# A change to a kernel

A Trainium2 kernel in Tile. Each change is traced through the code before it is run; then its result is given, and at the end why.

## The inputs

From the reference program:

~~~python
D_MODEL = 1024
BATCH = 1
SEQ = 1024
DEPTH = 1
N_META = 16
GRID_W = 64
HEAD_DIM = 128
N_Q_HEADS = 8
N_KV_HEADS = 2
Q_GROUP = N_Q_HEADS // N_KV_HEADS
Q_WIDTH = N_Q_HEADS * HEAD_DIM
KV_WIDTH = N_KV_HEADS * HEAD_DIM
RNN_WIDTH = D_MODEL
RNN_BLOCKS = 8
RNN_BLOCK = RNN_WIDTH // RNN_BLOCKS
CONV_W = 4
CONV_PAD_L = CONV_W // 2
CONV_PAD_R = CONV_W - 1 - CONV_PAD_L
RG_C = 8.0
ROPE_THETA = 10000.0
ROPE_AXIS_DIM = HEAD_DIM // 2
ROPE_PAIRS = ROPE_AXIS_DIM // 2
Q_BLOCK = 128
D_FF = ((8 * D_MODEL + 3 * 256 - 1) // (3 * 256)) * 256
IN_WIDTH = Q_WIDTH + 2 * KV_WIDTH + 2 * RNN_WIDTH + 2 * D_MODEL
EPS = 1e-6
kernel_name = 'hybrid_rglru_axial_gqa_encoder_block'
_drawn_inputs = setup_inputs
def setup_inputs(seed: int = 0) -> dict:
    key = jax.random.key(seed)
    ks = jax.random.split(key, 20)
    f32 = jnp.float32
    def nrm(k, shape, fan_in):
        return jax.random.normal(k, shape, f32) * (fan_in ** -0.5)
    x = jax.random.normal(ks[0], (BATCH, SEQ, D_MODEL), f32)
    meta_tokens = jax.random.normal(ks[1], (N_META, D_MODEL), f32)
    norm1_g = 1.0 + 0.05 * jax.random.normal(ks[2], (DEPTH, D_MODEL), f32)
    w_in = nrm(ks[3], (DEPTH, D_MODEL, IN_WIDTH), D_MODEL)
    conv_w = nrm(ks[4], (DEPTH, CONV_W, RNN_WIDTH), CONV_W)
    conv_b = 0.02 * jax.random.normal(ks[5], (DEPTH, RNN_WIDTH), f32)
    rg_wa = nrm(ks[6], (DEPTH, 2, RNN_BLOCKS, RNN_BLOCK, RNN_BLOCK), RNN_BLOCK)
    rg_ba = 0.02 * jax.random.normal(ks[7], (DEPTH, 2, RNN_WIDTH), f32)
    rg_wx = nrm(ks[8], (DEPTH, 2, RNN_BLOCKS, RNN_BLOCK, RNN_BLOCK), RNN_BLOCK)
    rg_bx = 0.02 * jax.random.normal(ks[9], (DEPTH, 2, RNN_WIDTH), f32)
    a_c = jax.random.uniform(ks[10], (DEPTH, 2, RNN_WIDTH), f32, 0.9, 0.999)
    s = a_c ** (1.0 / RG_C)
    rg_lambda = jnp.log(s) - jnp.log1p(-s)
    q_norm_g = 1.0 + 0.05 * jax.random.normal(ks[11], (DEPTH, HEAD_DIM), f32)
    k_norm_g = 1.0 + 0.05 * jax.random.normal(ks[12], (DEPTH, HEAD_DIM), f32)
    w_out = nrm(ks[13], (DEPTH, D_MODEL, D_MODEL), D_MODEL)
    norm2_g = 1.0 + 0.05 * jax.random.normal(ks[14], (DEPTH, D_MODEL), f32)
    w_ffn_in = nrm(ks[15], (DEPTH, D_MODEL, 2 * D_FF), D_MODEL)
    w_ffn_out = nrm(ks[16], (DEPTH, D_FF, D_MODEL), D_FF)
    return {'x': x, 'meta_tokens': meta_tokens, 'norm1_g': norm1_g, 'w_in': w_in,
            'conv_w': conv_w, 'conv_b': conv_b, 'rg_wa': rg_wa, 'rg_ba': rg_ba,
            'rg_wx': rg_wx, 'rg_bx': rg_bx, 'rg_lambda': rg_lambda,
            'q_norm_g': q_norm_g, 'k_norm_g': k_norm_g, 'w_out': w_out,
            'norm2_g': norm2_g, 'w_ffn_in': w_ffn_in, 'w_ffn_out': w_ffn_out}
def setup_inputs(seed=0):
    import zlib
    import numpy as np
    out = dict(_drawn_inputs(seed))
    spreads = {}
    factors = {'meta_tokens': 2.69, 'rg_ba': 41.979, 'rg_bx': 27.751, 'q_norm_g': 8.0, 'k_norm_g': 8.0}
    for name, (base, spread) in spreads.items():
        noise = np.random.default_rng([zlib.crc32(name.encode()), seed]).standard_normal(out[name].shape)
        drawn = base * np.exp(spread * noise) if base else spread * noise
        out[name] = __import__('jax').numpy.asarray(drawn.astype(out[name].dtype))
    for name, factor in factors.items():
        out[name] = (out[name] * factor).astype(out[name].dtype)
    return out
~~~

## The kernel

This version passes the check below.

~~~python
import math
from contextlib import ExitStack
import concourse.bass as bass
import concourse.tile as tile
from concourse import mybir
from concourse._compat import with_exitstack
F32 = mybir.dt.float32
F32R = mybir.dt.float32r
F16 = mybir.dt.float16
BF16 = mybir.dt.bfloat16
AF = mybir.ActivationFunctionType
ALU = mybir.AluOpType
AX = mybir.AxisListType
ENG = mybir.EngineType
PSUM = bass.MemoryType.PSUM
D = 1024
T = 1024
NM = 16
NK = T + NM
HD = 128
NH = 8
NKV = 2
NB = 8
DFF = 2816
NF = DFF // 128
EPS = 1e-6
C0 = NM + 512
PG = 4 * C0
KPAD = 1152
COL_Q, COL_K, COL_XR, COL_GR, COL_GA, COL_GM = 0, 1024, 1536, 2560, 3584, 4608
N_PAGES = 15
@with_exitstack
def tile_hybrid_encoder_block(
    ctx: ExitStack,
    tc: tile.TileContext,
    x: bass.AP,
    meta_tokens: bass.AP,
    norm1_g: bass.AP,
    w_in: bass.AP,
    conv_w: bass.AP,
    conv_b: bass.AP,
    rg_wa: bass.AP,
    rg_ba: bass.AP,
    rg_wx: bass.AP,
    rg_bx: bass.AP,
    rg_lambda: bass.AP,
    q_norm_g: bass.AP,
    k_norm_g: bass.AP,
    w_out: bass.AP,
    norm2_g: bass.AP,
    w_ffn_in: bass.AP,
    w_ffn_out: bass.AP,
    ident_in: bass.AP,
    cos_in: bass.AP,
    sin_in: bass.AP,
    out: bass.AP,
):
    nc = tc.nc
    V, S, G, PE, SP = nc.vector, nc.scalar, nc.gpsimd, nc.tensor, nc.sync
    x = x[0]
    out = out[0]
    w_in = w_in[0]
    w_out = w_out[0]
    w_ffn_in = w_ffn_in[0]
    w_ffn_out = w_ffn_out[0]
    dram = ctx.enter_context(tc.tile_pool(name="dram", bufs=1, space=bass.MemoryType.DRAM))
    const = ctx.enter_context(tc.tile_pool(name="const", bufs=1))
    pages = ctx.enter_context(tc.tile_pool(name="pages", bufs=N_PAGES))
    small = ctx.enter_context(tc.tile_pool(name="small", bufs=4))
    rawp = ctx.enter_context(tc.tile_pool(name="rawp", bufs=3))
    def page(shape, dtype, name):
        return pages.tile(shape, dtype, tag="pg", name=name)
    def raw_tile(shape):
        return rawp.tile(shape, F32, tag="raw", name="raw")
    def f32(ap):
        return ap.bitcast(F32)
    def split(src, hi, lo):
        S.activation(out=hi, in_=src, func=AF.Copy)
        V.tensor_tensor(out=lo, in0=src, in1=f32(hi), op=ALU.subtract)
    def mm3(ps, terms):
        n = len(terms)
        for k, (lh, ll, rh, rl) in enumerate(terms):
            PE.matmul(out=ps, lhsT=lh, rhs=rh, start=(k == 0), stop=False)
            PE.matmul(out=ps, lhsT=lh, rhs=rl, start=False, stop=False)
            PE.matmul(out=ps, lhsT=ll, rhs=rh, start=False, stop=(k == n - 1))
    ident = const.tile([128, 128], F32, name="ident")
    SP.dma_start(out=ident, in_=ident_in)
    q_d = [dram.tile([2, HD, T], F32, name=f"q_d{h}") for h in range(NH)]
    rm_d = [dram.tile([128, T], F32, name=f"rm_d{b}") for b in range(NB)]
    mix_d = [dram.tile([2, 4, 128, T], F32, name=f"mix_d{kh}") for kh in range(2)]
    def rstd(sq_sum, n, count, tag, scale=1.0):
        k = sq_sum.shape[1]
        v, sd, r, e = (small.tile([128, 4], F32, tag=tag + nm, name=tag + nm)[:n, :k] for nm in ("v", "s", "r", "e"))
        V.tensor_scalar(out=v, in0=sq_sum, scalar1=1.0 / count, scalar2=EPS, op0=ALU.mult, op1=ALU.add)
        S.activation(out=sd, in_=v, func=AF.Sqrt)
        V.reciprocal(out=r, in_=sd)
        V.tensor_tensor(out=e, in0=r, in1=r, op=ALU.mult)
        V.tensor_tensor(out=e, in0=e, in1=v, op=ALU.mult)
        V.tensor_scalar(out=e, in0=e, scalar1=-0.5 * scale, scalar2=1.5 * scale, op0=ALU.mult, op1=ALU.add)
        V.tensor_tensor(out=r, in0=r, in1=e, op=ALU.mult)
        return r
    def norm_rows(rows, n, gain, y):
        ss = small.tile([128, 1], F32, name="ss")
        S.activation(out=y, in_=rows, func=AF.Square, accum_out=ss[:n])
        r = rstd(ss[:n], n, D, "n")
        V.scalar_tensor_tensor(out=y, in0=rows, scalar=r, in1=gain[:n], op0=ALU.mult, op1=ALU.mult)
    def real(c):
        return NM if c == 0 else 0
    kv_pool = tc.tile_pool(name="kv", bufs=1)
    kvp = kv_pool.__enter__()
    kT = kvp.tile([128, 2, NKV, NK], F32R, name="kT")
    vt = kvp.tile([128, 9, 2, NKV * HD], F16, name="vt")
    undo = kvp.tile([128, 1], F32, name="undo")
    X = [[[None, None], [None, None]], [[None, None], [None, None]]]
    for hl in range(2):
        for kh in range(2):
            X[hl][kh][0] = page([128, 4, C0], F32R, f"xn{hl}{kh}0")
            X[hl][kh][1] = page([128, 4, 512], F32R, f"xn{hl}{kh}1")
    def xs(hl, kk, c, a, b):
        return X[hl][kk // 4][c][:, kk % 4, a:b]
    psp = tc.tile_pool(name="ps0", bufs=1, space=PSUM)
    ps0 = psp.__enter__()
    def bank0(name):
        tag, bufs = ("bs", 2) if name in ("xT", "gate") else ("bk", 6)
        return ps0.tile([128, 512], F32, tag=tag, bufs=bufs, name=name)
    def load_block(col):
        raw = raw_tile([128, 8, 128])
        SP.dma_start(out=raw, in_=w_in[:, col:col + 128].rearrange("(k p) c -> p k c", p=128))
        w = page([128, 2, 8, 128], F32R, "wblk")
        split(raw, w[:, 0], w[:, 1])
        return w
    def feat_project(ps, w, c, a, b):
        mm3(ps, [(w[:, 0, kk], w[:, 1, kk], xs(0, kk, c, a, b), xs(1, kk, c, a, b)) for kk in range(8)])
    REAL = [(0, NM, C0, 0), (1, 0, 512, 512)]
    ALL = [(0, 0, C0 // 2, 0), (0, C0 // 2, C0, C0 // 2), (1, 0, 512, C0)]
    def project(name, w, chunks):
        for c, a, e, o in chunks:
            ps = bank0(name)
            feat_project(ps[:, 0:e - a], w, c, a, e)
            yield ps[:, 0:e - a], o, e - a
    p1a_pool = tc.tile_pool(name="p1a", bufs=2)
    pa = p1a_pool.__enter__()
    g1b = pa.tile([128, D], F32, bufs=1, name="g1b")
    qgb = pa.tile([128, HD], F32, bufs=1, name="qgb")
    kgb = pa.tile([128, HD], F32, bufs=1, name="kgb")
    rope = page([128, 2, 8, HD], F32, "rope")
    cosT, sinT = rope[:, 0], rope[:, 1]
    vm = pa.tile([128, NKV * HD], F32, bufs=1, name="vm")
    xt = {}
    slots = []
    def load_x(t):
        if not slots:
            p = page([128, 2, D], F32, "xp")
            slots.extend([p[:, 0], p[:, 1]])
        d = slots.pop(0)
        if t == "m":
            xt[t] = d[:NM]
            SP.dma_start(out=xt[t], in_=meta_tokens)
        else:
            xt[t] = d
            SP.dma_start(out=d, in_=x[128 * t:128 * t + 128])
    def load_group(col):
        gp = []
        for j in range(4):
            raw = raw_tile([128, 2, 512])
            SP.dma_start(out=raw, in_=w_in[256 * j:256 * j + 256, col:col + 512].rearrange("(k p) c -> p k c", p=128))
            w = page([128, 2, 2, 512], F32R, "wgrp")
            split(raw, w[:, :, 0], w[:, :, 1])
            gp.append(w)
        return gp
    def emit_norm(t):
        n, c, o = (NM, 0, 0) if t == "m" else (128, t // 4, real(t // 4) + 128 * (t % 4))
        rows = xt.pop(t)
        y = pa.tile([128, D], F32, name="y")
        norm_rows(rows, n, g1b, y[:n])
        for kh in range(2):
            ps = bank0("xT")
            for k in range(4):
                PE.transpose(out=ps[:, n * k:n * k + n], in_=y[:n, 512 * kh + 128 * k:512 * kh + 128 * k + 128], identity=ident[:n, :n])
            src = ps[:, 0:4 * n].rearrange("p (k t) -> p k t", k=4)
            split(src, X[0][kh][c][:, :, o:o + n], X[1][kh][c][:, :, o:o + n])
    def nat_project(ps, w, c, o):
        mm3(ps, [(xs(0, kk, c, o, o + 128), xs(1, kk, c, o, o + 128), w[kk // 2][:, kk % 2, 0], w[kk // 2][:, kk % 2, 1]) for kk in range(8)])
    def swap_terms(dst, src, sn, nh):
        s4 = src.rearrange("p h (a f i) -> p h a f i", a=2, f=2)
        d4 = dst.rearrange("p h (a f i) -> p h a f i", a=2, f=2)
        n4 = sn.rearrange("p (a f i) -> p a f i", a=2, f=2)
        for f in range(2):
            V.tensor_tensor(
                out=d4[:, :, :, f], in0=s4[:, :, :, 1 - f],
                in1=n4[:, :, f].unsqueeze(1).to_broadcast([128, nh, 2, 32]), op=ALU.mult,
            )
    def head_norm_rope(ps, n, nh, gain, t, scale):
        src = ps.rearrange("p (h d) -> p h d", h=nh)
        sq = pa.tile([128, HD], F32, name="sq")
        ss = small.tile([128, 4], F32, name="hs")
        for h in range(nh):
            S.activation(out=sq[:n], in_=src[:, h], func=AF.Square, accum_out=ss[:n, h:h + 1])
        r = rstd(ss[:n, :nh], n, HD, "h", scale)
        qn = pa.tile([128, 4, HD], F32, bufs=3, name="qn")
        for h in range(nh):
            V.scalar_tensor_tensor(out=qn[:n, h], in0=src[:, h], scalar=r[:, h:h + 1], in1=gain[:n], op0=ALU.mult, op1=ALU.mult)
        if t == "m":
            return qn
        qs = pa.tile([128, 4, HD], F32, name="qs")
        swap_terms(qs[:, :nh], qn[:, :nh], sinT[:, t], nh)
        V.tensor_tensor(out=qn[:, :nh], in0=qn[:, :nh], in1=cosT[:, t].unsqueeze(1).to_broadcast([128, nh, HD]), op=ALU.mult)
        V.tensor_tensor(out=qn[:, :nh], in0=qn[:, :nh], in1=qs[:, :nh], op=ALU.add)
        return qn
    def emit_kv(t, w):
        c, o, n = (0, 0, NM) if t == "m" else (t // 4, real(t // 4) + 128 * (t % 4), 128)
        ps = bank0("kvps")
        nat_project(ps, w, c, o)
        if t == "m":
            S.activation(out=vm[:NM], in_=ps[:NM, 256:512], func=AF.Copy)
        else:
            S.activation(out=vf[:, t], in_=ps[:, 256:512], func=AF.Copy)
        return head_norm_rope(ps[:n, 0:256], n, NKV, kgb, t, 1.0)
    def emit_kT(t, kn):
        n, o = (NM, T) if t == "m" else (128, 128 * t)
        ps = bank0("kTps")
        for h in range(NKV):
            PE.transpose(out=ps[:, n * h:n * h + n], in_=kn[:n, h], identity=ident[:n, :n])
        split(ps[:, 0:NKV * n].rearrange("p (h t) -> p h t", h=NKV), kT[:, 0, :, o:o + n], kT[:, 1, :, o:o + n])
    def emit_q(t, w):
        ps = bank0("qps")
        nat_project(ps, w, t // 4, real(t // 4) + 128 * (t % 4))
        return head_norm_rope(ps, 128, 4, qgb, t, HD ** -0.5)
    def emit_qT(t, g, qn):
        ps = bank0("qTps")
        for h in range(4):
            PE.transpose(out=ps[:, 128 * h:128 * h + 128], in_=qn[:, h], identity=ident)
        st = pa.tile([128, 2, 4, 128], F32R, name="qst")
        split(ps.rearrange("p (h t) -> p h t", h=4), st[:, 0], st[:, 1])
        for h in range(4):
            SP.dma_start(out=q_d[4 * g + h][:, :, 128 * t:128 * t + 128].rearrange("l d t -> d l t"), in_=f32(st[:, :, h]))
    load_x(0)
    SP.dma_start(out=g1b, in_=norm1_g.to_broadcast([128, D]))
    wkv = load_group(COL_K)
    load_x("m")
    load_x(1)
    SP.dma_start(out=kgb, in_=k_norm_g.to_broadcast([128, HD]))
    SP.dma_start(out=cosT, in_=cos_in)
    SP.dma_start(out=sinT, in_=sin_in)
    SP.dma_start(out=qgb, in_=q_norm_g.to_broadcast([128, HD]))
    vf = pa.tile([128, 8, NKV * HD], F32, bufs=1, name="vf")
    emit_norm(0)
    emit_norm("m")
    emit_norm(1)
    ready = []
    def flush(lag):
        while len(ready) > lag:
            fn, *a = ready.pop(0)
            fn(*a)
    for t in list(range(8)) + ["m"]:
        if t != "m" and t + 2 < 8:
            load_x(t + 2)
            emit_norm(t + 2)
        ready.append((emit_kT, t, emit_kv(t, wkv)))
        flush(2)
    rows = pa.tile([88, 128], F32, bufs=1, name="rows")
    SP.dma_start(out=rows[0:16], in_=rg_ba[0].rearrange("r (b c) -> (r b) c", c=128))
    SP.dma_start(out=rows[16:32], in_=rg_bx[0].rearrange("r (b c) -> (r b) c", c=128))
    SP.dma_start(out=rows[32:48], in_=rg_lambda[0].rearrange("r (b c) -> (r b) c", c=128))
    SP.dma_start(out=rows[48:80], in_=conv_w[0].rearrange("j (b c) -> (j b) c", c=128))
    SP.dma_start(out=rows[80:88], in_=conv_b.rearrange("o (b c) -> (o b) c", c=128))
    cst = const.tile([128, 88], F32, name="cst")
    cL = const.tile([128, 16], F32, name="cL")
    ncL = const.tile([128, 16], F32, name="ncL")
    def emit_consts():
        ps = bank0("cps")
        PE.transpose(out=ps[:, 0:88], in_=rows, identity=ident[:88, :88])
        V.tensor_copy(out=cst, in_=ps[:, 0:88])
        lam = cst[:, 32:48]
        ng = const.tile([128, 16], F32, name="ng")
        z = const.tile([128, 16], F32, name="z")
        w = const.tile([128, 16], F32, name="lw")
        w2 = const.tile([128, 16], F32, name="lw2")
        acc = const.tile([128, 16], F32, name="lacc")
        V.tensor_scalar(out=ng, in0=lam, scalar1=-1.0, scalar2=None, op0=ALU.mult)
        V.tensor_tensor(out=z, in0=lam, in1=ng, op=ALU.min)
        S.activation(out=z, in_=z, func=AF.Exp)
        V.tensor_scalar(out=w, in0=z, scalar1=2.0, scalar2=None, op0=ALU.add)
        V.reciprocal(out=w, in_=w)
        V.tensor_tensor(out=w, in0=w, in1=z, op=ALU.mult)
        V.tensor_tensor(out=w2, in0=w, in1=w, op=ALU.mult)
        V.tensor_scalar(out=acc, in0=w2, scalar1=1.0 / 17, scalar2=1.0 / 15, op0=ALU.mult, op1=ALU.add)
        for k in (13, 11, 9, 7, 5, 3, 1):
            V.tensor_tensor(out=acc, in0=acc, in1=w2, op=ALU.mult)
            V.tensor_scalar(out=acc, in0=acc, scalar1=1.0 / k, scalar2=None, op0=ALU.add)
        V.tensor_tensor(out=acc, in0=acc, in1=w, op=ALU.mult)
        V.tensor_scalar(out=ng, in0=ng, scalar1=0.0, scalar2=None, op0=ALU.max)
        V.scalar_tensor_tensor(out=acc, in0=acc, scalar=2.0, in1=ng, op0=ALU.mult, op1=ALU.add)
        V.tensor_scalar(out=cL, in0=acc, scalar1=8.0, scalar2=None, op0=ALU.mult)
        V.tensor_scalar(out=ncL, in0=acc, scalar1=-8.0, scalar2=None, op0=ALU.mult)
    def emit_v():
        mx = small.tile([128, 2], F32, bufs=1, name="mx")
        V.memset(mx, 0.0)
        V.tensor_reduce(out=mx[:, 0:1], in_=vf, axis=AX.XY, op=ALU.max, apply_absolute_value=True)
        V.tensor_reduce(out=mx[:NM, 1:2], in_=vm[:NM], axis=AX.X, op=ALU.max, apply_absolute_value=True)
        m1 = small.tile([128, 1], F32, bufs=1, name="m1")
        V.tensor_tensor(out=m1, in0=mx[:, 0:1], in1=mx[:, 1:2], op=ALU.max)
        ma = small.tile([128, 1], F32, bufs=1, name="ma")
        G.partition_all_reduce(ma, m1, 128, bass.bass_isa.ReduceOp.absmax)
        V.tensor_scalar(out=ma, in0=ma, scalar1=1e-30, scalar2=None, op0=ALU.max)
        V.tensor_scalar(out=undo, in0=ma, scalar1=2.0 ** -28, scalar2=None, op0=ALU.mult)
        V.tensor_scalar(out=m1, in0=ma, scalar1=2.0 ** -14, scalar2=None, op0=ALU.mult)
        vsc = small.tile([128, 1], F32, bufs=1, name="vsc")
        V.reciprocal(out=vsc, in_=m1)
        V.memset(vt[:, 8], 0.0)
        for dst, src, n in ((vt[:, 0:8], vf, 128), (vt[:NM, 8:9], vm[:NM].unsqueeze(1), NM)):
            S.activation(out=dst[:, :, 0], in_=src, func=AF.Copy, scale=vsc[:n])
            V.scalar_tensor_tensor(out=dst[:, :, 1], in0=src, scalar=vsc[:n], in1=dst[:, :, 0], op0=ALU.mult, op1=ALU.subtract)
    for g in range(2):
        wq = load_group(COL_Q + 512 * g)
        for t in range(8):
            ready.append((emit_qT, t, g, emit_q(t, wq)))
            flush(2)
        if g == 0:
            emit_v()
    emit_consts()
    cols = [c + 128 * b for b in range(NB) for c in (COL_XR, COL_GM, COL_GR)] + [COL_GA]
    loaded = []
    def next_block():
        while cols and len(loaded) < 3:
            loaded.append(load_block(cols.pop(0)))
        return loaded.pop(0)
    xr0 = list(project("xr", next_block(), ALL))
    flush(0)
    p1a_pool.__exit__(None, None, None)
    p1b_pool = tc.tile_pool(name="p1b", bufs=1, reuse_waits="tile")
    pb = p1b_pool.__enter__()
    def load_gates(b):
        raw = pb.tile([128, 2, 2, 128], F32, name="graw")
        SP.dma_start(out=raw[:, :, 0], in_=rg_wa[0][:, b].rearrange("r c d -> c r d"))
        SP.dma_start(out=raw[:, :, 1], in_=rg_wx[0][:, b].rearrange("r c d -> c r d"))
        w = pb.tile([128, 2, 2, 2, 128], F32R, name="gw")
        split(raw, w[:, 0], w[:, 1])
        return w
    def xr_project(b, parts):
        xp = pb.tile([128, NK + 3], F32, name="xrp")
        G.memset(xp[:, 0:2], 0.0)
        G.memset(xp[:, NK + 2:NK + 3], 0.0)
        for ps, o, n in parts:
            S.activation(out=xp[:, 2 + o:2 + o + n], in_=ps, func=AF.Copy)
        xc = pb.tile([128, NK], F32, bufs=2, name="xc")
        S.activation(out=xc, in_=xp[:, 0:NK], func=AF.Identity, scale=cst[:, 48 + b:49 + b], bias=cst[:, 80 + b:81 + b])
        for j in range(1, 4):
            V.scalar_tensor_tensor(
                out=xc, in0=xp[:, j:j + NK], scalar=cst[:, 48 + 8 * j + b:49 + 8 * j + b], in1=xc, op0=ALU.mult, op1=ALU.add,
            )
        xh = pb.tile([128, 2, NK], F32R, name="xch")
        split(xc, xh[:, 0], xh[:, 1])
        return xc, xh
    def gm_project(b, w):
        sg = pb.tile([128, T], F32, name="sg")
        for ps, o, n in project("gm", w, REAL):
            S.activation(out=sg[:, o:o + n], in_=ps, func=AF.Sigmoid)
        return sg
    def gr_project(b, w, sg, tg):
        for ps, o, n in project("gr", w, REAL):
            t = tg[:, o:o + n]
            S.activation(out=t, in_=ps, func=AF.Square)
            V.tensor_scalar(out=t, in0=t, scalar1=0.044715, scalar2=1.0, op0=ALU.mult, op1=ALU.add)
            V.tensor_tensor(out=t, in0=t, in1=ps, op=ALU.mult)
            S.activation(out=t, in_=t, func=AF.Tanh, scale=math.sqrt(2.0 / math.pi))
            V.scalar_tensor_tensor(out=t, in0=t, scalar=1.0, in1=ps, op0=ALU.add, op1=ALU.mult)
            V.scalar_tensor_tensor(out=t, in0=t, scalar=0.5, in1=sg[:, o:o + n], op0=ALU.mult, op1=ALU.mult)
            yield
    def gates(b, gw, xh):
        ri = []
        for r in range(2):
            p = page([128, 2, NK], F32, "ri")
            ri.append(p)
            for kind in range(2):
                wh, wl = gw[:, 0, r, kind], gw[:, 1, r, kind]
                bias = cst[:, 16 * kind + 8 * r + b:16 * kind + 8 * r + b + 1]
                for c, a, e, o in ALL if r == 0 else REAL:
                    ps = bank0("gate")[:, 0:e - a]
                    a = o if r == 0 else NM + o
                    e = a + ps.shape[1]
                    mm3(ps, [(wh, wl, xh[:, 0, a:e], xh[:, 1, a:e])])
                    S.activation(out=p[:, kind, a:e], in_=ps, func=AF.Sigmoid, bias=bias)
        return ri
    def decays(b, ri, xc):
        aa = []
        for r in range(2):
            p = ri[r]
            lo = 0 if r == 0 else NM
            q = page([128, 2, NK], F32, "aa")
            aa.append(q)
            rr, ii = p[:, 0, lo:NK], p[:, 1, lo:NK]
            a1, a2 = q[:, 0, lo:NK], q[:, 1, lo:NK]
            cc = slice(8 * r + b, 8 * r + b + 1)
            S.activation(out=a1, in_=rr, func=AF.Exp, scale=ncL[:, cc])
            S.activation(out=a2, in_=a1, func=AF.Square)
            S.activation(out=rr, in_=rr, func=AF.Tanh, scale=cL[:, cc])
            V.scalar_tensor_tensor(out=rr, in0=a2, scalar=1.0, in1=rr, op0=ALU.add, op1=ALU.mult)
            V.tensor_tensor(out=ii, in0=ii, in1=xc[:, lo:NK], op=ALU.mult)
        return aa
    def scans(b, ri, aa, tg):
        for r in range(2):
            rr = ri[r][:, 0, (0 if r == 0 else NM):NK]
            S.activation(out=rr, in_=rr, func=AF.Sqrt)
        for r in range(2):
            p, q = ri[r], aa[r]
            lo = 0 if r == 0 else NM
            rr, ii, a1 = p[:, 0, lo:NK], p[:, 1, lo:NK], q[:, 0, lo:NK]
            V.tensor_tensor(out=ii, in0=ii, in1=rr, op=ALU.mult)
            if r:
                rr, ii, a1 = rr[:, ::-1], ii[:, ::-1], a1[:, ::-1]
            V.tensor_tensor_scan(out=rr, data0=a1, data1=ii, initial=0.0, op0=ALU.mult, op1=ALU.add)
        hf, hb = ri[0][:, 0, NM:NK], ri[1][:, 0, NM:NK]
        V.tensor_tensor(out=hf, in0=hf, in1=hb, op=ALU.add)
        V.tensor_tensor(out=hf, in0=hf, in1=tg, op=ALU.mult)
        SP.dma_start(out=rm_d[b], in_=hf)
    gw = load_gates(0)
    conv = xr_project(0, xr0)
    for b in range(NB):
        sg = gm_project(b, next_block())
        tg = pb.tile([128, T], F32, name="tg")
        gr = gr_project(b, next_block(), sg, tg)
        next(gr)
        ri = gates(b, gw, conv[1])
        w = next_block()
        if b + 1 < NB:
            gw = load_gates(b + 1)
        next(gr)
        aa = decays(b, ri, conv[0])
        if b + 1 < NB:
            conv = xr_project(b + 1, project("xr", w, ALL))
        scans(b, ri, aa, tg)
    w_ga = w
    def load_head(h):
        q = page([128, 2, T], F32R, "qh")
        G.dma_start(out=q, in_=q_d[h].rearrange("l d t -> d l t"))
        return q
    p1b_pool.__exit__(None, None, None)
    psp.__exit__(None, None, None)
    p2_pool = tc.tile_pool(name="p2", bufs=2, reuse_waits="tile")
    p2 = p2_pool.__enter__()
    psp = tc.tile_pool(name="ps2", bufs=1, space=PSUM, reuse_waits="tile")
    ps2 = psp.__enter__()
    SB = [ps2.tile([128, 3, 512], F32, name=f"S{i}") for i in range(2)]
    KC = 348
    for s in SB:
        V.memset(s[:, 2, NK - 2 * KC:KC], -1e30)
    PP = [p2.tile([128, 2, KPAD], F16, bufs=1, name=f"PP{i}") for i in range(3)]
    for p in PP:
        G.memset(p[:, :, NK:KPAD], 0.0)
    n_tile = [0]
    PT = {}
    def emit_scores(h, i, q):
        kv = h // 4
        n = n_tile[0]
        n_tile[0] += 1
        s = SB[n % 2]
        pair = PP[n % 3]
        for j in range(3):
            a, e = KC * j, min(KC * j + KC, NK)
            qs = slice(128 * i, 128 * i + 128)
            mm3(s[:, j, 0:e - a], [(q[:, 0, qs], q[:, 1, qs], kT[:, 0, kv, a:e], kT[:, 1, kv, a:e])])
        nm = small.tile([128, 1], F32, name="nm")
        V.tensor_reduce(out=nm, in_=s[:, :, 0:KC], axis=AX.XY, op=ALU.max, negate=True)
        p = p2.tile([128, 3, KC], F32, name="p")
        den = small.tile([128, 1], F32, name="den")
        S.activation(out=p, in_=s[:, :, 0:KC], func=AF.Exp, bias=nm, accum_out=den)
        r = small.tile([128, 1], F32, name="pr")
        V.tensor_scalar(out=den, in0=den, scalar1=2.0 ** -14, scalar2=None, op0=ALU.mult)
        V.reciprocal(out=r, in_=den)
        pf = p.rearrange("p j k -> p (j k)")[:, 0:NK]
        S.activation(out=pair[:, 0, 0:NK], in_=pf, func=AF.Copy, scale=r)
        V.scalar_tensor_tensor(out=pair[:, 1, 0:NK], in0=pf, scalar=r, in1=pair[:, 0, 0:NK], op0=ALU.mult, op1=ALU.subtract)
        if i % 2 == 0:
            PT[h, i // 2] = p2.tile([128, 18, 256], F16, name="PT")
        SP.dma_start_transpose(
            out=PT[h, i // 2][:, :, 128 * (i % 2):128 * (i % 2) + 128], in_=pair.rearrange("p l k -> p (l k)"),
        )
    def emit_pv(h, u, gar):
        kv = h // 4
        pt = PT.pop((h, u))
        ps = ps2.tile([128, 256], F32, name="pv")
        vs = slice(HD * kv, HD * kv + HD)
        terms = [(j, 0, j) for j in range(9)] + [(j, 0, 9 + j) for j in range(9)] + [(j, 1, j) for j in range(9)]
        for n, (j, hl, m) in enumerate(terms):
            PE.matmul(out=ps, lhsT=vt[:, j, hl, vs], rhs=pt[:, m], start=(n == 0), stop=(n == len(terms) - 1))
        c = slice(256 * u, 256 * u + 256)
        V.scalar_tensor_tensor(out=gar[:, 0, c], in0=ps, scalar=undo, in1=gar[:, 0, c], op0=ALU.mult, op1=ALU.mult)
        V.tensor_tensor(out=gar[:, 1, c], in0=gar[:, 1, c], in1=gar[:, 0, c], op=ALU.add)
        if h < NH - 1:
            st = p2.tile([128, 2, 256], F32R, name="mst")
            split(gar[:, 1, c], st[:, 0], st[:, 1])
            SP.dma_start(out=mix_d[h // 4][:, h % 4, :, c].rearrange("l d t -> d l t"), in_=f32(st))
        elif u % 2 == 1:
            cs = slice(256 * u - 256, 256 * u + 256)
            split(gar[:, 1, cs], M[0][1][u // 2][:, 3], M[1][1][u // 2][:, 3])
    def ga_steps(h):
        w = w_ga if h == 0 else load_block(COL_GA + 128 * h)
        gar = page([128, 2, T], F32, "gar")
        SP.dma_start(out=gar[:, 1], in_=rm_d[h])
        def steps():
            for c in range(2):
                ps = ps2.tile([128, 512], F32, name="gap")
                a = real(c)
                for k4 in range(4):
                    for kk in (2 * k4, 2 * k4 + 1):
                        lh, ll, rh, rl = w[:, 0, kk], w[:, 1, kk], xs(0, kk, c, a, a + 512), xs(1, kk, c, a, a + 512)
                        PE.matmul(out=ps, lhsT=lh, rhs=rh, start=(kk == 0), stop=False)
                        PE.matmul(out=ps, lhsT=lh, rhs=rl, start=False, stop=False)
                        PE.matmul(out=ps, lhsT=ll, rhs=rh, start=False, stop=(kk == 7))
                    if k4 == 3:
                        V.tensor_copy(out=gar[:, 0, 512 * c:512 * c + 512], in_=ps)
                    yield
            S.activation(out=gar[:, 0], in_=gar[:, 0], func=AF.Sigmoid)
            yield
        return gar, steps()
    M = [[[None, None], [None, None]], [[None, None], [None, None]]]
    def load_mix(c):
        for kh in range(2):
            k = 4 - kh
            for hl in range(2):
                M[hl][kh][c] = page([128, 4, 512], F32R, f"M{hl}{kh}{c}")
                G.dma_start(out=M[hl][kh][c][:, 0:k], in_=mix_d[kh][hl, 0:k, :, 512 * c:512 * c + 512].rearrange("h d t -> d h t"))
    def load_wout(n, js=range(4), alloc=None):
        ws = []
        for j in js:
            raw = raw_tile([128, 2, 512])
            SP.dma_start(out=raw, in_=w_out[256 * j:256 * j + 256, 512 * n:512 * n + 512].rearrange("(k p) c -> p k c", p=128))
            w = (alloc or page)([128, 2, 2, 512], F32R, "wo")
            split(raw, w[:, :, 0], w[:, :, 1])
            ws.append(w)
        return ws
    hres = {}
    def load_h(c):
        for j in range(2):
            p = page([128, 2, D], F32, "h")
            for i in range(2):
                t = 4 * c + 2 * j + i
                hres[t] = p[:, i]
                SP.dma_start(out=hres[t], in_=x[128 * t:128 * t + 128])
    def out_tile(t, n, wo, ps):
        c, o = t // 4, 128 * (t % 4)
        mm3(ps, [
            (M[0][kk // 4][c][:, kk % 4, o:o + 128], M[1][kk // 4][c][:, kk % 4, o:o + 128], wo[kk // 2][:, kk % 2, 0], wo[kk // 2][:, kk % 2, 1])
            for kk in range(8)
        ])
        hs = hres[t][:, 512 * n:512 * n + 512]
        V.tensor_tensor(out=hs, in0=hs, in1=ps, op=ALU.add)
    pend = []
    gar, steps = {}, iter(())
    q = load_head(0)
    gar[0], steps = ga_steps(0)
    for _ in range(4):
        next(steps)
    wo = []
    for h in range(NH):
        for i in range(8):
            emit_scores(h, i, q)
            if i == 1 and h + 1 < NH:
                q_n = load_head(h + 1)
            next(steps, None)
            if i == 4:
                next(steps, None)
                if h + 1 < NH:
                    gar[h + 1], steps = ga_steps(h + 1)
                    next(steps)
            if i % 2 == 0 and len(pend) > 1:
                u = pend.pop(0)
                emit_pv(*u, gar[u[0]])
            if i % 2 == 1:
                pend.append((h, i // 2))
            if h == NH - 1 and i >= 4:
                wo += load_wout(0, [i - 4])
            if h == NH - 1 and i == 4:
                load_mix(0)
                load_h(0)
        q = q_n
    load_mix(1)
    for t in range(4):
        out_tile(t, 0, wo, SB[t // 3][:, t % 3])
        if t < 2:
            u = pend.pop(0)
            emit_pv(*u, gar[u[0]])
    p2_pool.__exit__(None, None, None)
    psp.__exit__(None, None, None)
    kv_pool.__exit__(None, None, None)
    p3_pool = tc.tile_pool(name="p3", bufs=1, reuse_waits="tile")
    p3 = p3_pool.__enter__()
    psp = tc.tile_pool(name="ps3", bufs=1, space=PSUM, reuse_waits="tile")
    ps3 = psp.__enter__()
    def bank(name):
        return ps3.tile([128, 512], F32, tag="bk", bufs=8, name=name)
    def page3(shape, dtype, name):
        return p3.tile(shape, dtype, tag="pg3", bufs=4, name=name)
    g2b = p3.tile([128, D], F32, name="g2b")
    SP.dma_start(out=g2b, in_=norm2_g.to_broadcast([128, D]))
    HN = [[[None, None], [None, None]], [[None, None], [None, None]]]
    def norm2_rows(t):
        y = p3.tile([128, D], F32, tag="y", bufs=2, name="y2")
        norm_rows(hres[t], 128, g2b, y)
        return y
    def norm2_T(t, y):
        c, o = t // 4, 128 * (t % 4)
        for kh in range(2):
            ps = bank("hT")
            for k in range(4):
                kk = 4 * kh + k
                PE.transpose(out=ps[:, 128 * k:128 * k + 128], in_=y[:, 128 * kk:128 * kk + 128], identity=ident)
            if HN[0][kh][c] is None:
                for hl in range(2):
                    nm = f"hn{hl}{kh}{c}"
                    HN[hl][kh][c] = page([128, 4, 512], F32R, nm) if c or kh else p3.tile([128, 4, 512], F32R, name=nm)
            split(ps.rearrange("p (k t) -> p k t", k=4), HN[0][kh][c][:, :, o:o + 128], HN[1][kh][c][:, :, o:o + 128])
    ys = []
    for c in range(2):
        for n in range(2):
            if n or c:
                wo = load_wout(n, alloc=page3)
            if c and not n:
                load_h(1)
            for t in range(4 * c, 4 * c + 4):
                if n or c:
                    out_tile(t, n, wo, bank("ops"))
                if ys:
                    norm2_T(*ys.pop(0))
                if n == 1:
                    ys.append((t, norm2_rows(t)))
    def load_ffn(f):
        ws = []
        for col in (128 * f, DFF + 128 * f):
            raw = raw_tile([128, 8, 128])
            SP.dma_start(out=raw, in_=w_ffn_in[:, col:col + 128].rearrange("(k p) c -> p k c", p=128))
            w = page([128, 2, 8, 128], F32R, "wi")
            split(raw, w[:, 0], w[:, 1])
            ws.append(w)
        raw = raw_tile([128, D])
        SP.dma_start(out=raw, in_=w_ffn_out[128 * f:128 * f + 128])
        w = page3([128, 2, D], F32R, "wfo")
        split(raw, w[:, 0], w[:, 1])
        return ws[0], ws[1], w
    def ffn_in(f, wg, wu, c):
        pg, pu = bank("pg"), bank("pu")
        for ps, w in ((pg, wg), (pu, wu)):
            mm3(ps, [(w[:, 0, kk], w[:, 1, kk], HN[0][kk // 4][c][:, kk % 4], HN[1][kk // 4][c][:, kk % 4]) for kk in range(8)])
        sg = p3.tile([128, 512], F32, tag="sg", bufs=2, name="sg3")
        S.activation(out=sg, in_=pg, func=AF.Silu)
        V.tensor_tensor(out=sg, in0=sg, in1=pu, op=ALU.mult)
        cs = slice(512 * c, 512 * c + 512)
        split(sg, act[f][:, 0, cs], act[f][:, 1, cs])
    def ffn_out(f, w):
        for t in range(8):
            for n in range(2):
                ts, ns = slice(128 * t, 128 * t + 128), slice(512 * n, 512 * n + 512)
                ps = bank("po")
                mm3(ps, [(act[f][:, 0, ts], act[f][:, 1, ts], w[:, 0, ns], w[:, 1, ns])])
                V.tensor_tensor(out=hres[t][:, ns], in0=hres[t][:, ns], in1=ps, op=ALU.add)
            if f == NF - 1:
                SP.dma_start(out=out[128 * t:128 * t + 128], in_=hres[t])
        act.pop(f)
    act = {}
    wo_prev = None
    for f in range(NF):
        wg, wu, wo = load_ffn(f)
        act[f] = page3([128, 2, T], F32R, "act")
        ffn_in(f, wg, wu, 0)
        while ys:
            norm2_T(*ys.pop(0))
        ffn_in(f, wg, wu, 1)
        if wo_prev is not None:
            ffn_out(f - 1, wo_prev)
        wo_prev = wo
    ffn_out(NF - 1, wo_prev)
    p3_pool.__exit__(None, None, None)
    psp.__exit__(None, None, None)
_INS = [
    "x", "meta_tokens", "norm1_g", "w_in", "conv_w", "conv_b", "rg_wa", "rg_ba", "rg_wx", "rg_bx", "rg_lambda",
    "q_norm_g", "k_norm_g", "w_out", "norm2_g", "w_ffn_in", "w_ffn_out",
]
_OUTS = [((1, 1024, 1024), "float32")]
def _constants():
    import numpy as np
    grid_w, pairs = 64, 32
    inv = np.exp(-np.log(np.float32(10000.0)) * np.arange(pairs, dtype=np.float32) / np.float32(pairs)).astype(np.float32)
    tok = np.arange(T)
    ang = np.stack([(tok // grid_w).astype(np.float32)[:, None] * inv, (tok % grid_w).astype(np.float32)[:, None] * inv], 1)
    cos, sin = np.cos(ang).astype(np.float32), np.sin(ang).astype(np.float32)
    cos = np.stack([cos, cos], 2).reshape(8, 128, HD).transpose(1, 0, 2)
    sin = np.stack([-sin, sin], 2).reshape(8, 128, HD).transpose(1, 0, 2)
    return {
        "ident": np.eye(128, dtype=np.float32),
        "cos": np.ascontiguousarray(cos),
        "sin": np.ascontiguousarray(sin),
    }
def kernel(**inputs):
    import numpy as _np
    import concourse.bacc as _bacc
    import concourse.tile as _tile
    from concourse import mybir as _mybir
    from concourse.bass_utils import run_bass_kernel_spmd as _run
    nc = _bacc.Bacc("TRN2", target_bir_lowering=False, num_devices=1)
    arrays, args = {}, []
    for name, a in [(n, inputs[n]) for n in _INS] + list(_constants().items()):
        a = _np.ascontiguousarray(a)
        arrays[f"in_{name}_dram"] = a
        args.append(nc.dram_tensor(f"in_{name}_dram", a.shape, _mybir.dt.from_np(a.dtype), kind="ExternalInput").ap())
    for i, (shape, dtype) in enumerate(_OUTS):
        dt = _mybir.dt.from_np(_np.dtype(dtype))
        args.append(nc.dram_tensor(f"out_{i}_dram", shape, dt, kind="ExternalOutput").ap())
    with _tile.TileContext(nc) as tc:
        tile_hybrid_encoder_block(tc, *args)
    r = _run(nc, [arrays], core_ids=[0])
    got = tuple(r.results[0][f"out_{i}_dram"] for i in range(len(_OUTS)))
    return got[0]
~~~

## The check

Each version is built for the chip and then run in the instruction-level simulator with its race detector on. The run must end, and the outputs must be finite and agree with the reference within bounds. A version can fail by a data race, a semaphore race, a deadlock, NaN or inf, wrong values, a read of memory that it has not written, or a refusal by the build. The simulator fills memory that was never written with NaN and refuses most reads of bytes that still belong to an earlier tile. Tile gives a tile its slot at its first write; tiles of one tag take their slots in the order in which the code first writes them, while other ready work may be reordered; a deadlock over slots is found when the kernel is built.

## Change 1, to the kernel above

~~~diff
--- before.py
+++ after.py
@@ -74,9 +74,9 @@
         return rawp.tile(shape, F32, tag="raw", name="raw")
     def f32(ap):
         return ap.bitcast(F32)
-    def split(src, hi, lo):
+    def split(src, hi, lo, eng=None):
         S.activation(out=hi, in_=src, func=AF.Copy)
-        V.tensor_tensor(out=lo, in0=src, in1=f32(hi), op=ALU.subtract)
+        (eng or V).tensor_tensor(out=lo, in0=src, in1=f32(hi), op=ALU.subtract)
     def mm3(ps, terms):
         n = len(terms)
         for k, (lh, ll, rh, rl) in enumerate(terms):
@@ -303,7 +303,7 @@
         ma = small.tile([128, 1], F32, bufs=1, name="ma")
         G.partition_all_reduce(ma, m1, 128, bass.bass_isa.ReduceOp.absmax)
         V.tensor_scalar(out=ma, in0=ma, scalar1=1e-30, scalar2=None, op0=ALU.max)
-        V.tensor_scalar(out=undo, in0=ma, scalar1=2.0 ** -28, scalar2=None, op0=ALU.mult)
+        V.tensor_scalar(out=undo, in0=ma, scalar1=2.0 ** -29, scalar2=None, op0=ALU.mult)
         V.tensor_scalar(out=m1, in0=ma, scalar1=2.0 ** -14, scalar2=None, op0=ALU.mult)
         vsc = small.tile([128, 1], F32, bufs=1, name="vsc")
         V.reciprocal(out=vsc, in_=m1)
@@ -430,7 +430,10 @@
         if b + 1 < NB:
             conv = xr_project(b + 1, project("xr", w, ALL))
         scans(b, ri, aa, tg)
-    w_ga = w
+    ga0 = page([128, 2, T], F32, "gar")
+    SP.dma_start(out=ga0[:, 1], in_=rm_d[0])
+    for ps, o, n in project("ga", w, REAL):
+        S.activation(out=ga0[:, 0, o:o + n], in_=ps, func=AF.Tanh, scale=0.5)
     def load_head(h):
         q = page([128, 2, T], F32R, "qh")
         G.dma_start(out=q, in_=q_d[h].rearrange("l d t -> d l t"))
@@ -485,35 +488,32 @@
         for n, (j, hl, m) in enumerate(terms):
             PE.matmul(out=ps, lhsT=vt[:, j, hl, vs], rhs=pt[:, m], start=(n == 0), stop=(n == len(terms) - 1))
         c = slice(256 * u, 256 * u + 256)
-        V.scalar_tensor_tensor(out=gar[:, 0, c], in0=ps, scalar=undo, in1=gar[:, 0, c], op0=ALU.mult, op1=ALU.mult)
-        V.tensor_tensor(out=gar[:, 1, c], in0=gar[:, 1, c], in1=gar[:, 0, c], op=ALU.add)
+        V.scalar_tensor_tensor(out=gar[:, 0, c], in0=gar[:, 0, c], scalar=1.0, in1=ps, op0=ALU.add, op1=ALU.mult)
+        G.scalar_tensor_tensor(out=gar[:, 1, c], in0=gar[:, 0, c], scalar=undo, in1=gar[:, 1, c], op0=ALU.mult, op1=ALU.add)
         if h < NH - 1:
             st = p2.tile([128, 2, 256], F32R, name="mst")
-            split(gar[:, 1, c], st[:, 0], st[:, 1])
+            split(gar[:, 1, c], st[:, 0], st[:, 1], G)
             SP.dma_start(out=mix_d[h // 4][:, h % 4, :, c].rearrange("l d t -> d l t"), in_=f32(st))
         elif u % 2 == 1:
             cs = slice(256 * u - 256, 256 * u + 256)
             split(gar[:, 1, cs], M[0][1][u // 2][:, 3], M[1][1][u // 2][:, 3])
-    def ga_steps(h):
-        w = w_ga if h == 0 else load_block(COL_GA + 128 * h)
-        gar = page([128, 2, T], F32, "gar")
-        SP.dma_start(out=gar[:, 1], in_=rm_d[h])
-        def steps():
-            for c in range(2):
-                ps = ps2.tile([128, 512], F32, name="gap")
-                a = real(c)
-                for k4 in range(4):
-                    for kk in (2 * k4, 2 * k4 + 1):
-                        lh, ll, rh, rl = w[:, 0, kk], w[:, 1, kk], xs(0, kk, c, a, a + 512), xs(1, kk, c, a, a + 512)
-                        PE.matmul(out=ps, lhsT=lh, rhs=rh, start=(kk == 0), stop=False)
-                        PE.matmul(out=ps, lhsT=lh, rhs=rl, start=False, stop=False)
-                        PE.matmul(out=ps, lhsT=ll, rhs=rh, start=False, stop=(kk == 7))
-                    if k4 == 3:
-                        V.tensor_copy(out=gar[:, 0, 512 * c:512 * c + 512], in_=ps)
-                    yield
-            S.activation(out=gar[:, 0], in_=gar[:, 0], func=AF.Sigmoid)
-            yield
-        return gar, steps()
+    def load_gar(h):
+        g = page([128, 2, T], F32, "gar")
+        SP.dma_start(out=g[:, 1], in_=rm_d[h])
+        return g
+    def ga_steps(w, gar):
+        for c in range(2):
+            ps = ps2.tile([128, 512], F32, name="gap")
+            a = real(c)
+            for k4 in range(4):
+                for kk in (2 * k4, 2 * k4 + 1):
+                    lh, ll, rh, rl = w[:, 0, kk], w[:, 1, kk], xs(0, kk, c, a, a + 512), xs(1, kk, c, a, a + 512)
+                    PE.matmul(out=ps, lhsT=lh, rhs=rh, start=(kk == 0), stop=False)
+                    PE.matmul(out=ps, lhsT=lh, rhs=rl, start=False, stop=False)
+                    PE.matmul(out=ps, lhsT=ll, rhs=rh, start=False, stop=(kk == 7))
+                if k4 == 3:
+                    S.activation(out=gar[:, 0, 512 * c:512 * c + 512], in_=ps, func=AF.Tanh, scale=0.5)
+                yield
     M = [[[None, None], [None, None]], [[None, None], [None, None]]]
     def load_mix(c):
         for kh in range(2):
@@ -547,23 +547,20 @@
         hs = hres[t][:, 512 * n:512 * n + 512]
         V.tensor_tensor(out=hs, in0=hs, in1=ps, op=ALU.add)
     pend = []
-    gar, steps = {}, iter(())
+    gar, steps = {0: ga0}, iter(())
     q = load_head(0)
-    gar[0], steps = ga_steps(0)
-    for _ in range(4):
-        next(steps)
     wo = []
     for h in range(NH):
         for i in range(8):
             emit_scores(h, i, q)
             if i == 1 and h + 1 < NH:
                 q_n = load_head(h + 1)
+            if i == 2 and h + 1 < NH:
+                w_ga = load_block(COL_GA + 128 * (h + 1))
+                gar[h + 1] = load_gar(h + 1)
+            if i == 4 and h + 1 < NH:
+                steps = ga_steps(w_ga, gar[h + 1])
             next(steps, None)
-            if i == 4:
-                next(steps, None)
-                if h + 1 < NH:
-                    gar[h + 1], steps = ga_steps(h + 1)
-                    next(steps)
             if i % 2 == 0 and len(pend) > 1:
                 u = pend.pop(0)
                 emit_pv(*u, gar[u[0]])
~~~

### Trace

1. Hunks in order.
- `split` gains `eng=None`; the subtract can run on `G`.
- `undo` becomes `ma * 2**-29` (was `2**-28`).
- After the `b` loop: new page `ga0` (tag `pg`), an SP load of `rm_d[0]`, a projection in `ps0` under tag `bk`, and Tanh into `ga0[:, 0]`.
- `emit_pv`: a Vector op with immediate 1.0, then a GpSimd op with `undo`; the `mst` split passes `G`.
- `ga_steps` takes `w, gar`, yields 8 times instead of 9, and evacuates `gap` by Tanh. `load_gar` is new.
- Driver: `gar` starts with `ga0`, the four warm-up steps go, blocks load at `i == 2`, steps start at `i == 4`.

2. Arithmetic. The old result was sigmoid(g)·ps·undo + rm. The new op makes (tanh(g/2)+1)·ps, which is 2·sigmoid(g)·ps, and multiplies by half the old `undo`. Scales: `vsc` is 2^14/ma and the probabilities carry 2^14, so ps carries 2^28/ma; the factor ma·2^-29 leaves sigmoid(g)·attention. For very negative g, 1+tanh loses relative digits, but the absolute error stays near fp32 rounding, and it is added to rm. The values agree.

3. Does any head still use a sigmoid gate, or the old `undo`? Head 0 gets Tanh with `scale=0.5` in the new loop; heads 1 to 7 get it in `ga_steps`. `undo` is read only in `emit_pv`. No mixed path exists.

4. `ga0` projection. `w` is the 25th entry of `cols`, COL_GA, taken by `next_block()` at b=7. `project("ga", w, REAL)` gives (0,16,528,0) and (1,0,512,512), so each ps is [128,512] and lands at columns 0:512 and 512:1024. All of `ga0[:, 0]` is written. The name "ga" is neither "xT" nor "gate", so `bank0` picks tag `bk` with 6 banks beside 2 for `bs`, making 8. The pool closes only after these reads. Rebinding `ps, o, n` at function level touches no helper, since each binds its own.

5. Page slots at the handover: X 8, `ri` 2, `aa` 2, `w` 1 make 13; `ga0` makes 14, `qh` 15. By then `ri` and `aa` can be released. A `gar` page is 8192 bytes against 8448 for X, so the slot size is unchanged.

6. Step count. For h=0, `iter(())` serves i=0..3. At i=4 `ga_steps(w_ga, gar[1])` begins, and nexts at i=4,5,6,7 run c=0, k4=0..3, with Tanh into columns 0:512 at i=7. At h=1, i=0..3 run c=1, with Tanh into 512:1024 at i=3. That is 8 nexts for 8 yields, and i=4 then replaces a finished generator. For h=7 the last part ends at i=3, with no new generator at i=4.

7. Is a gate read before its write? `pend` gets (0,0) at i=1 and (0,1) at i=3; (0,0) pops at i=4, (0,1) at i=6. At h=1, (0,2) pops at i=0, (0,3) at i=2, (1,0) at i=4. `gar[1][:, 0]` was complete at i=3. `gar[0]` was complete before phase 2. The same pattern holds through h=7, whose (7,2) and (7,3) pop after the loop.

8. Slots in the middle, where the earlier block load could overflow. At h=1, i=2, before the pop of (0,3): X 8, q1 and q2 2, the old `w` still read at i=2 and i=3, the new `w`, and `gar[0]`, `gar[1]`, `gar[2]`. That is 8+2+2+3 = 15, exactly `N_PAGES`. Does rebinding `w_ga` damage the running generator? No, it holds its own argument `w`. The 15th page needs only q0 gone, whose last reads are the scores of (0,7), earlier in the code. The next page is q3 at h=2, i=1, after `gar[0]` and the old `w` have ended.
At h=0, i=2 the count is 8+2+1+1+1 = 13. At h=6, i=2 it is again 15.

9. Last head. X and the block end with the step at h=7, i=3, and `gar[6]` with the pop at i=2. From i=4: `gar[7]`, q7, wo 4, M(0) 4, h 2 make 12. `load_mix(1)` adds 4 after q7's last scores: 1+4+8+2 = 15. At i=4 the order is wo, M, h; every slot they wait for is released by earlier code.

10. GpSimd queue. It now mixes `load_head` and `load_mix` DMAs with compute. Can a queued DMA waiting for a page block GpSimd work that would release that page? `load_head(h+1)` at i=1 adds to X 8, q, the old `w`, and two `gar` pages: 13 live, so two are spare. `load_mix(1)` needs q7 released by PE reads of scores; those wait on Vector's maximum and Scalar's Exp of SB, and neither needs a later GpSimd op. `load_mix(0)` needs X and `mix_d` of heads up to 6, whose split ops precede it. No cycle closes.

11. Operand rules. Vector op: in0 `gar` in SBUF, in1 `ps` in PSUM, hence one PSUM input. GpSimd op: `gar[:, 0]`, `undo`, `gar[:, 1]`, all SBUF; the split reads `gar[:, 1]` and `st[:, 0]` and writes `st[:, 1]`, also SBUF. The Trainium skill's GPSIMD page bars PSUM operands, and none appears. Whether `scalar_tensor_tensor` is accepted on that engine is the open point: the Trainium skill does not say, naming only `tensor_tensor` among two-input ops. No printed line refuses it.

12. Ordering. `gar[:, 1, c]` goes from the SP load to GpSimd's add, then to Scalar and GpSimd and the DMA (for h=7 to Scalar and Vector, with no DMA). All are tile accesses, so waits are generated. `mst` has two buffers, and its DMA reads both halves after both writers. `gap` is one bank: the c=1 start waits for Scalar's Tanh of c=0. Phase 2 PSUM stays 6+1+1 = 8 banks. The in-place ops use identical ranges.

13. Weighing. No fault was followed to a failure. The riskiest access is the new block page at h=1, i=2; it closes on the count of 15 against `N_PAGES = 15`. The remaining risk is builder acceptance of the GpSimd three-operand op. The forecast is that the version passes.

Verdict before the run: it passes the check (chance of passing: 83 in 100).

### Result

The version was refused by the build.

~~~text
ValueError: I-4645: Engine Pool is invalid for TensorScalarPtr instruction. Must be DVE. A scalar_tensor_tensor runs only on the Vector engine (DVE), and the compiler refuses the program. Use nc.vector.scalar_tensor_tensor
  line 707, in kernel: tile_hybrid_encoder_block(tc, *args)
  line 566, in tile_hybrid_encoder_block: emit_pv(*u, gar[u[0]])
  line 492, in emit_pv: G.scalar_tensor_tensor(out=gar[:, 1, c], in0=gar[:, 0, c], scalar=undo, in1=gar[:, 1, c], op0=ALU.mult, op1=ALU.add)
~~~

## Trying a fix

The build refuses I-4645: the Pool engine is invalid for a TensorScalarPtr instruction, and a `scalar_tensor_tensor` runs only on the Vector engine. The frame at line 492 is the second op of `emit_pv`, which change 1 writes as `G.scalar_tensor_tensor(... scalar=undo ...)`; the frame at line 566 is its first call in the driver, for head 0. Step 11 leaves exactly this acceptance open and the forecast then assumes it. A repair can supply the product by `undo` plus the addition of `gar[:, 1, c]` on an engine that accepts the form. Issuing the same op on `V` keeps the Tanh gate and the halved `undo`. Splitting it into a GpSimd multiply by a pointer scalar could meet the same refusal. No other printed line puts this op on `G`; the `mst` split there is a `tensor_tensor` and stays.

~~~diff
--- before.py
+++ after.py
@@ -490,5 +490,5 @@
         c = slice(256 * u, 256 * u + 256)
         V.scalar_tensor_tensor(out=gar[:, 0, c], in0=gar[:, 0, c], scalar=1.0, in1=ps, op0=ALU.add, op1=ALU.mult)
-        G.scalar_tensor_tensor(out=gar[:, 1, c], in0=gar[:, 0, c], scalar=undo, in1=gar[:, 1, c], op0=ALU.mult, op1=ALU.add)
+        V.scalar_tensor_tensor(out=gar[:, 1, c], in0=gar[:, 0, c], scalar=undo, in1=gar[:, 1, c], op0=ALU.mult, op1=ALU.add)
         if h < NH - 1:
             st = p2.tile([128, 2, 256], F32R, name="mst")
~~~

The engine is now the one the message asks for, with the same operands and arithmetic, all three inputs in SBUF. No tile or page is added, so the peak stays at 15 of `N_PAGES = 15` and phase 2 at 8 PSUM banks. What the refusal may still hide is the GpSimd subtract of the `mst` split with its F32R output, or a slot deadlock at that full count. `tensor_tensor` is a known GpSimd op and every awaited slot is released by earlier code, so a pass is likely. Chance of passing: 88 in 100.

The patched version passed the check.

The pass confirms that the refused engine was the fault and that the rest builds and agrees, the `mst` subtract on `G` included. The patch cures it, though nothing here was run on a chip. It gives up one part of the change: the `undo` product and addition are on Vector again, as the old addition was. No other printed line needs mending.

## Why change 1 failed

The rule is the message's own: `scalar_tensor_tensor` is accepted on the Vector engine alone, wherever its operands lie. Before the change every such call in the kernel was on `V`, and the addition in `emit_pv` was a Vector `tensor_tensor`, so the restriction was never met. The program is refused while it is being built, so no value and no order of events plays a part.

On a chip. The build refuses this version, so no program exists and nothing reaches a chip.

The trace in hindsight. Step 11 reached the deciding line and let it go. It called acceptance "the open point", then closed with "No printed line refuses it". Its check that every operand lay in SBUF settles only the PSUM rule and does not establish that the instruction exists on that engine. The printed kernel gave a warning rather than the rule: this was the first `scalar_tensor_tensor` on `G`. Step 13 then ranked the page count at h=1, i=2 as the riskiest access and the instruction as a leftover, although the instruction was the one item without a closing line.

The page counts hold. In step 10, X 8, q, the old `w` and two `gar` pages sum to 12, and the page that `load_head(h+1)` adds makes the 13 it states, with two spare. The sum of 15 in step 8 also recounts correctly, and the patched version passed with it unchanged.

To carry over. When a change moves an operation from `nc.vector` to `nc.gpsimd`, check that this exact instruction form is allowed on GpSimd as well as where its operands lie. `scalar_tensor_tensor` is refused there, while the `tensor_tensor` subtract of the `mst` split passed the check on GpSimd here.
